# A change to a kernel

A Trainium2 kernel in Tile. Each change is traced through the code before it is run; then its result is given, and at the end why.

## The inputs

From the reference program:

~~~python
D_MODEL = 1024
BATCH = 1
SEQ = 512
DEPTH = 2
EPS = 1e-6
DA_HEADS = 8
DA_QK_DIM = 64
DA_V_DIM = 2 * DA_QK_DIM
DA_WIDTH = DA_HEADS * DA_V_DIM
Q_BLOCK = 128
ML_HEADS = 4
ML_QK_DIM = 128
ML_V_DIM = 256
ML_WIDTH = ML_HEADS * ML_V_DIM
ML_CHUNK = 128
CONV_WIDTH = 4
SG_GROUPS = 8
SG_CHUNK = 128
SG_WIDTH = 2 * D_MODEL
SG_GROUP_DIM = SG_WIDTH // SG_GROUPS
EVEN_SIZES = (
    DA_HEADS * 2 * DA_QK_DIM,
    DA_HEADS * 2 * DA_QK_DIM,
    DA_WIDTH,
    DA_WIDTH,
    2 * ML_HEADS * ML_QK_DIM,
    ML_WIDTH,
    ML_HEADS,
    ML_HEADS,
    ML_WIDTH,
    ML_WIDTH,
)
EVEN_IN = sum(EVEN_SIZES)
ODD_SIZES = (SG_WIDTH, SG_WIDTH, SG_WIDTH)
ODD_IN = sum(ODD_SIZES)
kernel_name = "hybrid_diffattn_mlstm_gmlp_block"
_drawn_inputs = setup_inputs
def setup_inputs(seed: int = 0) -> dict:
    key = jax.random.key(seed)
    ks = jax.random.split(key, 24)
    f32 = jnp.float32
    def nrm(k, shape, scale):
        return jax.random.normal(k, shape, f32) * scale
    def gain(k, n):
        return 1.0 + 0.05 * jax.random.normal(k, (n,), f32)
    return {
        "x": nrm(ks[0], (BATCH, SEQ, D_MODEL), 1.0),
        "l0_pre_g": gain(ks[1], D_MODEL),
        "l0_w_in": nrm(ks[2], (D_MODEL, EVEN_IN), D_MODEL ** -0.5),
        "l0_b_igate": nrm(ks[3], (ML_HEADS,), 0.1),
        "l0_b_fgate": 3.0 + nrm(ks[4], (ML_HEADS,), 0.5),
        "l0_conv_w": nrm(ks[5], (CONV_WIDTH, 2 * ML_HEADS * ML_QK_DIM), CONV_WIDTH ** -0.5),
        "l0_conv_b": nrm(ks[6], (2 * ML_HEADS * ML_QK_DIM,), 0.02),
        "l0_lambda_q1": nrm(ks[7], (DA_QK_DIM,), 0.1),
        "l0_lambda_k1": nrm(ks[8], (DA_QK_DIM,), 0.1),
        "l0_lambda_q2": nrm(ks[9], (DA_QK_DIM,), 0.1),
        "l0_lambda_k2": nrm(ks[10], (DA_QK_DIM,), 0.1),
        "l0_da_head_g": gain(ks[11], DA_V_DIM),
        "l0_ml_head_g": gain(ks[12], ML_V_DIM),
        "l0_w_out": nrm(ks[13], (DA_WIDTH + ML_WIDTH, D_MODEL), (DA_WIDTH + ML_WIDTH) ** -0.5),
        "l0_post_g": gain(ks[14], D_MODEL),
        "l1_pre_g": gain(ks[15], D_MODEL),
        "l1_w_in": nrm(ks[16], (D_MODEL, ODD_IN), D_MODEL ** -0.5),
        "l1_sg_norm_g": gain(ks[17], SG_WIDTH),
        "l1_w_spatial": nrm(ks[18], (SG_GROUPS, SG_CHUNK, SG_CHUNK), SG_CHUNK ** -0.5),
        "l1_b_spatial": 1.0 + nrm(ks[19], (SG_GROUPS, SG_CHUNK), 0.1),
        "l1_w_out": nrm(ks[20], (SG_WIDTH, D_MODEL), SG_WIDTH ** -0.5),
        "l1_post_g": gain(ks[21], D_MODEL),
    }
def setup_inputs(seed=0):
    import zlib
    import numpy as np
    out = dict(_drawn_inputs(seed))
    spreads = {}
    factors = {'l0_b_igate': 64.0,
     'l0_conv_b': 4.158,
     'l0_lambda_k1': 22.8,
     'l0_lambda_q2': 24.028,
     'l0_lambda_k2': 41.591,
     'l1_sg_norm_g': 3.481,
     'l0_lambda_q1': 8.0}
    for name, (base, spread) in spreads.items():
        noise = np.random.default_rng([zlib.crc32(name.encode()), seed]).standard_normal(out[name].shape)
        drawn = base * np.exp(spread * noise) if base else spread * noise
        out[name] = __import__('jax').numpy.asarray(drawn.astype(out[name].dtype))
    for name, factor in factors.items():
        out[name] = (out[name] * factor).astype(out[name].dtype)
    return out
~~~

## The kernel

This version passes the check below. Parts that the changes do not touch are left out, as marked.

~~~python
from concourse import bass as _bass
from concourse import mybir as _my
from concourse.masks import make_identity
F32 = _my.dt.float32
F32R = _my.dt.float32r
BF16 = _my.dt.bfloat16
AF = _my.ActivationFunctionType
ALU = _my.AluOpType
AX = _my.AxisListType
P = 128
T = 512
NT = T // P
# ... lines 13 to 43 left out
def hybrid_kernel(tc, x, pre_g0, w_in0, b_ig, b_fg, conv_w, conv_b, lq1, lk1, lq2, lk2,
# ... lines 45 to 51 left out
    with ExitStack() as ctx:
        big = ctx.enter_context(tc.tile_pool(name="big", bufs=1))
        wk = ctx.enter_context(tc.tile_pool(name="wk", bufs=1))
        ps = ctx.enter_context(tc.tile_pool(name="ps", bufs=1, space=PSUM))
        dr = ctx.enter_context(tc.tile_pool(name="dr", bufs=1, space=_bass.MemoryType.DRAM))
        def slot(tag, name, dtype=F32, shape=(P, 4, 512)):
            return big.tile(list(shape), dtype, name=name, tag=tag)
# ... lines 59 to 66 left out
        nc.gpsimd.affine_select(out=tri, in_=tri, pattern=[[-1, P]], compare_op=ALU.is_ge,
                                fill=NEG, base=0, channel_multiplier=1)
# ... lines 69 to 72 left out
        def rstd_of(dst, ssum, n, k):
            nc.vector.tensor_scalar(dst, ssum, 1.0 / n, EPS, ALU.mult, ALU.add)
            nc.gpsimd.tensor_tensor(dst, dst, mhalf[:, :k], ALU.pow)
        rows = wk.tile([P, P], F32, name="rows", tag="sz", bufs=2)
        v8 = lambda a, k: a.rearrange("(k p) -> k p", k=k)
        q8 = slot("Q8", "q8")
        gb0 = q8[:, 0:2, :].rearrange("p a b -> p (a b)")
        p8 = slot("P8", "p8")
# ... lines 81 to 87 left out
        xs = [slot("B0", "x01"), slot("B1", "x23")]
        raw0 = [slot("A0", "raw03"), slot("A1", "raw47")]
# ... lines 90 to 110 left out
        warm = wk.tile([P, 512], BF16, name="warm", tag="sz", bufs=2)
        nc.vector.memset(warm, 0.0)
        wps = pst("t", "wps")
        def warm_up(n):
            for _ in range(n):
# ... lines 116 to 142 left out
        groups = []
        STREAM = ([(u, n) for u, (_, _, ks) in enumerate(UNITS) for n in range(len(ks))]
                  + [(len(UNITS) + g, n) for g in range(len(GROUPS)) for n in range(28)])
        on_pool, h_on_dve = set(), H_DVE
        pieces = {}
        state = {"next": 0, "raw": None, "unit": 0, "pair": None}
        def load_raw(u, n):
# ... lines 150 to 153 left out
            raw = wk.tile([P, 2, 512], F32, name=f"raw{u}_{n}", tag="raw", bufs=3)
# ... lines 155 to 157 left out
        def new_pair(nm):
            return [wk.tile([P, 2, 512], F32R, name=f"{w}{nm}", tag=w, bufs=WB // 2)
                    for w in ("wh", "wl")]
        def split_next():
# ... lines 162 to 165 left out
            if u >= len(UNITS):
                if n % 2 == 0:
                    groups[u - len(UNITS)].item(n // 2)
# ... lines 169 to 172 left out
            if n % 2 == 0:
                state["pair"] = new_pair(f"{u}_{n}")
# ... lines 175 to 179 left out
            eng = nc.gpsimd if (u, n) in on_pool else nc.vector
            eng.tensor_tensor(wl, raw[:, n % 2, :], wh, ALU.subtract)
            pieces[u, n] = (wh, wl)
        def need(g):
            while state["next"] < min(g, len(STREAM)):
                split_next()
        clock = {"t": 0, "due": [], "next": 0, "quiet": False}
        bg = []
        def later(dt, fn, soft=False):
            clock["due"].append((clock["t"] + dt, fn, soft))
# ... lines 190 to 199 left out
        class Unit:
            def __init__(self, kind, ah, al):
# ... lines 202 to 205 left out
                self.base = STREAM.index((self.u, 0))
                self.outs = None
            def mm(self, i, n, ms=(0, 1, 2)):
                need(self.base + n + 1)
                if self.outs is None:
                    self.outs = [ps.tile([P, 512], F32, name=f"pj{self.u}_{m}", tag="pj", bufs=4)
# ... lines 212 to 225 left out
        def project(kind, ah, al, consumer, tail=2, quiet=None, before_tail=None):
            un = Unit(kind, ah, al)
            nk = len(un.ks)
            for n in range(0, nk - tail, 2):
                for i in range(4):
                    un.mm(i, n)
                    un.mm(i, n + 1)
                    if i % 2 == 0:
                        need(min(un.base + n + AHEAD + i // 2, un.base + max(n + AHEAD, nk) + 9))
            if quiet is not None:
                for i in range(4):
                    clock["quiet"] = i >= QS
                    un.mm(i, nk - 2)
                    if i % 2 == 0:
                        need(un.base + nk - 2 + AHEAD + i // 2)
# ... lines 241 to 243 left out
            if before_tail is not None:
                before_tail()
            for i in range(4):
                for n in range(nk - tail, nk):
                    un.mm(i, n)
                    if tail > 2:
                        need(un.base + nk - tail + 8 + (i > 1) + (n - nk + tail if i == 3 else 0))
                if tail == 2 and i % 2 == 0:
                    need(un.base + nk - 2 + AHEAD + i // 2)
                consumer(i, un.outs[i])
            clock["quiet"] = False
        def norm_transpose(i, xns, hT, lT, hf, nm):
            b = pst("s", f"xnT{i}{hf}_{nm}")
# ... lines 257 to 259 left out
            src = b[:].rearrange("p (k t) -> p k t", k=4)
            nc.scalar.copy(o_h, src)
            nc.vector.tensor_tensor(lT[hf][:, :, i * P:(i + 1) * P], src, o_h, ALU.subtract)
        def sumsq(dst, src, n=512):
            junk = wk.tile([P, 1024], BF16, name="junk", tag="junk", bufs=1)
            nc.scalar.activation(junk[:, :n], src, AF.Square, accum_out=dst)
        hT = [slot(f"H{k}", f"hT{k}", F32R) for k in range(2)]
        lT = [slot(f"H{k + 2}", f"lT{k}", F32R) for k in range(2)]
# ... lines 268 to 288 left out
        def scale0(i, rs, xn=None, hfs=(0, 1)):
            if xn is None:
# ... lines 291 to 297 left out
        def new_mv(p):
            t = slot(f"W{p}", f"mv{p}", F32, (P, 4, 2, 258))
# ... lines 300 to 314 left out
        need(1)
# ... lines 316 to 318 left out
        need(2)
# ... lines 320 to 322 left out
        need(4)
# ... lines 324 to 329 left out
        need(5)
        un0.mm(1, 0)
        norm_transpose(0, xns[0], hT, lT, 1, 0)
        need(6)
# ... lines 334 to 336 left out
        need(7)
        un0.mm(1, 3)
        need(8)
# ... lines 340 to 356 left out
        need(un0.base + 9)
        for i in (2, 3):
            for n in range(8):
# ... lines 360 to 364 left out
                if i == 3:
                    need(un0.base + 8 + n - 1)
            c0_(i, un0.outs[i])
        other_cols()
        N0 = slot("N0", "n0misc", F32, (P, 2048))
# ... lines 370 to 374 left out
        lv = wk.tile([P, 4, 64], F32, name="lv", tag="sz", bufs=2)
# ... lines 376 to 381 left out
        nMb = slot("B0", "nMb")
# ... lines 383 to 388 left out
        def gates():
            wifs = wk.tile([P, 8, 16], F32R, name="wifs")
            nc.scalar.copy(wifs[:, :, 0:8], wif)
            nc.vector.tensor_tensor(wifs[:, :, 8:16], wif, wifs[:, :, 0:8], ALU.subtract)
# ... lines 393 to 408 left out
            for dst, o in ((gi, 0), (xf, 4)):
                nc.vector.tensor_tensor(dst[:].rearrange("p (c h) -> p c h", c=4),
# ... lines 411 to 429 left out
            nc.vector.scalar_tensor_tensor(lf, xf, 0.0, acc, ALU.min, ALU.subtract)
            ldot = st(2, "ldot")
            for n in range(2):
                nc.vector.tensor_tensor(lv[:, 2 * n, :], lv[:, 2 * n, :], lv[:, 2 * n + 1, :],
                                        ALU.mult)
                nc.vector.tensor_reduce(ldot[:, n:n + 1], lv[:, 2 * n, :], axis=AX.X, op=ALU.add)
            nc.scalar.activation(ldot, ldot, AF.Exp)
            nc.vector.tensor_scalar(nlam, ldot[:, 1:2], ldot[:, 0:1], -LAM_INIT, ALU.subtract, ALU.add)
# ... lines 438 to 445 left out
            nc.vector.tensor_tensor(rr, igr, bcum, ALU.subtract)
# ... lines 447 to 471 left out
            nc.vector.tensor_tensor(decay, mpb[:, 0:16], mpb[:, 16:32], ALU.subtract)
            nc.scalar.activation(decay, decay, AF.Exp)
            nc.vector.tensor_scalar(negM, cm, mpb[:16, 32:33], -1.0, ALU.max, ALU.mult)
            nc.vector.tensor_tensor(lenm, negM, bcum, ALU.subtract)
# ... lines 476 to 485 left out
            nc.vector.tensor_tensor(wcol, rcol, mpb[:, 16:32], ALU.subtract)
# ... lines 487 to 499 left out
        mq = slot("M0", "mq")
        mk = slot("M1", "mk")
        xp = slot("W1", "xp", F32, (P, 4, 516))
# ... lines 503 to 505 left out
        def conv(dst, blk0):
            for i in range(4):
# ... lines 508 to 513 left out
                nc.scalar.activation(dst[:, i, :], t, AF.Silu, bias=col(C_CB + b))
# ... lines 515 to 533 left out
        def ml_a(c, h):
# ... lines 535 to 538 left out
            nm = nMb[:, c, h * P:(h + 1) * P]
# ... lines 540 to 542 left out
            nc.vector.tensor_scalar(mt[:, 0, :], nm, rcol[:, j:j + 1], 0.0,
                                    ALU.add, ALU.min)
            nc.scalar.activation(mt[:, 0, :], mt[:, 0, :], AF.Exp)
            nc.gpsimd.affine_select(out=mt[:, 1, :], in_=mt[:, 0, :], pattern=[[1, P]],
                                    compare_op=ALU.is_ge, fill=0.0, base=0, channel_multiplier=-1)
            if c > 0:
                nc.scalar.activation(mt[:, 2, :], nm, AF.Exp, bias=mpb[:, j:j + 1])
# ... lines 550 to 589 left out
        def copy_consumer(dst, scale=None):
            def f(i, o):
                if scale is None:
                    nc.scalar.copy(dst[:, i, :], o)
                else:
                    nc.scalar.activation(dst[:, i, :], o, AF.Copy, scale=scale)
            return f
        def da_v(p):
            dv[p] = slot(("V0", "M0")[p], f"dv{p}")
            project("nat", ah0, al0, copy_consumer(dv[p]))
        LO, HI = slice(0, 64), slice(64, 128)
        def da_k(p, tags):
            def f(i, o):
                if i == 0:
                    if p == 1:
                        drain(ga0)
                    dk[p] = [slot(t, f"{n}{p}", F32R) for t, n in zip(tags, ("ka", "kb", "kla", "klb"))]
# ... lines 607 to 611 left out
                nc.vector.tensor_tensor(kla[LO, i, :], o[LO, :], ka[LO, i, :], ALU.subtract)
                nc.vector.tensor_tensor(klb[HI, i, :], o[HI, :], kb[HI, i, :], ALU.subtract)
# ... lines 614 to 616 left out
        def da_q(p, tags):
            qa, qb = (slot(t, f"{n}{p}", F32R) for t, n in zip(tags, ("qa", "qb")))
            dq[p] = (qa, qb)
            def f(i, o):
                nc.scalar.activation(qa[LO, i, :], o[LO, :], AF.Copy, scale=0.125)
                nc.scalar.activation(qb[HI, i, :], o[HI, :], AF.Copy, scale=0.125)
                nc.vector.scalar_tensor_tensor(qa[HI, i, :], o[LO, :], 0.125, qa[LO, i, :],
                                               ALU.mult, ALU.subtract)
                nc.vector.scalar_tensor_tensor(qb[LO, i, :], o[HI, :], 0.125, qb[HI, i, :],
                                               ALU.mult, ALU.subtract)
            project("tr", ah0, al0, f)
        def att_a(p, h, i):
            nk = (i + 1) * P
            nm = f"{p}{h}{i}"
            if i == 3:
                r0s[p, h] = wk.tile([P, 4], F32, name=f"r0{p}{h}", tag="r0", bufs=3)
            sm = st(4, f"sm{nm}")
            nmx = st(2, f"nm{nm}")
            pr = half("p")
            n2 = max(nk, 256)
            for c in range(2):
                s = pst("s", f"sc{nm}{c}")
# ... lines 639 to 644 left out
                nc.vector.reduce_max(nmx[:, c:c + 1], s[:, :nk], axis=AX.X, negate=True)
                nc.scalar.activation(pr[:, c, :nk], s[:, :nk], AF.Exp, bias=nmx[:, c:c + 1],
                                     accum_out=sm[:, c:c + 1])
            return pr, sm, nk, r0s[p, h][:, i:i + 1]
        def att_a2(pr, sm, nk, r0):
# ... lines 650 to 653 left out
            nc.vector.scalar_tensor_tensor(pr[:, 0, :nk], pr[:, 1, :nk], sm[:, 3:4], pr[:, 0, :nk],
                                           ALU.mult, ALU.add)
        def att_b(p, h, i, pr):
            nk = (i + 1) * P
            nm = f"{p}{h}{i}"
            tp = pst("t", f"at{nm}")
            for kb in range(i + 1):
                nc.tensor.transpose(tp[:, kb * P:(kb + 1) * P], pr[:, 0, kb * P:(kb + 1) * P], ident)
# ... lines 662 to 673 left out
        def head_norm(p, h):
# ... lines 675 to 680 left out
            nc.vector.tensor_reduce(am, od, axis=AX.X, op=ALU.max, apply_absolute_value=True)
# ... lines 682 to 705 left out
        def attention(p):
            items = [(h, i) for h in range(4) for i in (3, 2, 1, 0)]
            pr, aT, todo = {}, {}, set()
            def second(n):
                if n in todo:
                    todo.remove(n)
                    att_a2(*pr[n])
            for n in range(len(items) + 3):
                if 0 <= n - 3 < len(items):
                    att_c(p, *items[n - 3], aT.pop(n - 3))
                    if items[n - 3][1] == 0:
                        g = head_norm(p, items[n - 3][0])
                        next(g)
                        for dt in HN:
                            later(dt, lambda g=g: next(g), SOFT)
                if 0 <= n - 2 < len(items):
                    second(n - 2)
                    aT[n - 2] = att_b(p, *items[n - 2], pr.pop(n - 2)[0])
                if n < len(items):
                    pr[n] = att_a(p, *items[n])
                    todo.add(n)
                    later(3, lambda n=n: second(n))
                yield ATT[p][items[n][1]] if n < len(items) else 4
        yh, yl = {}, {}
        def transpose_y(e, srcs, g, dst_h, dst_l):
# ... lines 731 to 734 left out
            nc.vector.scalar_tensor_tensor(dst_l, b, g, dst_h, ALU.mult, ALU.subtract)
        def da_z(p, slots):
            def f(i, o):
                sz = wk.tile([P, 512], F32, name=f"dz{p}{i}", tag="sz", bufs=2)
                nc.scalar.activation(sz, o, AF.Silu)
                nc.gpsimd.tensor_tensor(dv[p][:, i, :], dv[p][:, i, :], sz, ALU.mult)
            project("nat", ah0, al0, f, quiet=AF.Silu)
            def g():
                yield YW
                yh[p] = slot(slots[0], f"yh{p}", F32R)
                yl[p] = slot(slots[1], f"yl{p}", F32R)
# ... lines 746 to 751 left out
        def ml_o(p):
            ss = wk.tile([P, 4, 2], F32, name=f"mss{p}")
            def f(i, o):
                sz = wk.tile([P, 512], F32, name=f"mo{p}{i}", tag="sz", bufs=2)
                nc.scalar.activation(sz, o, AF.Sigmoid)
                nc.gpsimd.tensor_tensor(mv[p][:, i, :, 0:256], mv[p][:, i, :, 0:256],
                                        sz[:].rearrange("p (h d) -> p h d", h=2), ALU.mult)
# ... lines 759 to 763 left out
                for h in range(2):
                    later(SQ[p][0] + SQ[p][1] * (2 * i + h), lambda h=h: square(h), SOFT2)
            project("nat", ah0, al0, f, quiet=AF.Sigmoid)
            mrs[p] = ss
        def ml_z(p, slots):
            def f(i, o):
                sz = wk.tile([P, 512], F32, name=f"mz{p}{i}", tag="sz", bufs=2)
                nc.scalar.activation(sz, o, AF.Silu)
                for h in range(2):
                    v = mv[p][:, i, h, 0:256]
                    nc.vector.scalar_tensor_tensor(v, v, mrs[p][:, i, h:h + 1],
                                                   sz[:, h * 256:(h + 1) * 256], ALU.mult, ALU.mult)
            project("nat", ah0, al0, f, quiet=AF.Silu)
            def g():
                yield YW
                yh[2 + p] = slot(slots[0], f"yh{2 + p}", F32R)
                yl[2 + p] = slot(slots[1], f"yl{2 + p}", F32R)
# ... lines 781 to 805 left out
        drain(ga1)
        bg.append(da_z(1, ("B0", "B1")))
        h1t = []
        def h1(i, hf):
            return h1t[i // 2][:, 2 * (i % 2) + hf, :]
        def load_h1():
            for t, n in (("W1", "h1a"), ("M0", "h1b")):
                h1t.append(slot(t, n))
                for i in range(2):
                    r0 = (2 * len(h1t) - 2 + i) * P
                    nc.gpsimd.dma_start(h1t[-1][:, 2 * i:2 * i + 2, :],
                                        x[r0:r0 + P, :].rearrange("p (h d) -> p h d", h=2))
            yield
        bg.append(load_h1())
        h1d = dr.tile([T, D], F32, name="h1d")
        gs = slot("Q8", "gains")
        gb = gs[:, 0:2, :].rearrange("p a b -> p (a b)")
        nc.gpsimd.dma_start(gb, post_g0.partition_broadcast(P))
        for hf in range(2):
            nc.gpsimd.dma_start(gs[:, 2 + hf, :],
                                pre_g1[hf * 512:(hf + 1) * 512].partition_broadcast(P))
        y0 = slot("N0", "y0")
        y1 = slot("P8", "y1")
        sp = wk.tile([P, 4, 2], F32, name="sp0")
        U_, S_ = {}, {}
        XT = dict(B11="A0", B21="A1", B12="V1", B22="M1", U2="B0")
# ... lines 832 to 839 stand in the diff
            d = S_[nm] = new_split(nm)
            nc.scalar.copy(d[:, 0], src)
            (nc.gpsimd if pool else nc.vector).tensor_tensor(d[:, 1], src, d[:, 0], ALU.subtract)
        class Group:
# ... lines 844 to 901 stand in the diff
                for n, ph in enumerate(self.order):
                    S = S_[ACT_[ph]]
                    start = ph in ("P1", "P6", "Q5")
                    byt = self.g == 0 and ph == "P6"
# ... lines 906 to 912 stand in the diff
                            k = 2 * pr + kk
                            sh, sl_ = S[:, 0, k, :], S[:, 1, k, :]
                            if kind == "nat":
                                x_ = slice(q * P, (q + 1) * P)
                                ops = ((sh[:, x_], wh[:, kk, :]), (sh[:, x_], wl[:, kk, :]),
                                       (sl_[:, x_], wh[:, kk, :]))
                                for m, (l, r) in enumerate(ops):
                                    nc.tensor.matmul(o, lhsT=l, rhs=r,
                                                     start=(start and k == 0 and m == 0),
                                                     stop=(k == 3 and m == 2), skip_group_check=True)
                            else:
                                for f in range(2):
                                    x_ = slice((2 * q + f) * P, (2 * q + f + 1) * P)
                                    ops = ((wh[:, kk, x_], sh), (wh[:, kk, x_], sl_),
                                           (wl[:, kk, x_], sh))
                                    for m, (l, r) in enumerate(ops):
                                        nc.tensor.matmul(o[:, f * 256:(f + 1) * 256], lhsT=l, rhs=r,
                                                         start=(start and k == 0 and m == 0 and f == 0),
                                                         stop=(k == 3 and m == 2),
                                                         skip_group_check=True)
                            tick()
                        if pr == 1:
                            hook(ph, q, o)
        def new_su(g):
            return [wk.tile([P, 2, 512], F32, name=f"{n}{g}", tag="raw", bufs=3)
# ... lines 938 to 946 stand in the diff
                    nc.vector.tensor_tensor(o, o, s1[:, q, :], ALU.add)
                    nc.scalar.copy(u2[:, q, :], o)
                elif ph == "P2":
# ... lines 950 to 969 stand in the diff
        Af = [slot("H0", "Af0"), slot("H1", "Af1")]
        def turned(i, xn, hf):
            b = pst("s", f"xnT{i}{hf}_1")
            for k in range(4):
                nc.tensor.transpose(b[:, k * P:(k + 1) * P], xn[:, hf, k * P:(k + 1) * P], ident)
            return b[:].rearrange("p (k t) -> p k t", k=4)
        def split_tile(nm, t, src):
            if t == 0:
                S_[nm] = new_split(nm)
            d = S_[nm]
            ts_ = slice(t * P, (t + 1) * P)
            nc.scalar.copy(d[:, 0, :, ts_], src)
            nc.vector.tensor_tensor(d[:, 1, :, ts_], src, d[:, 0, :, ts_], ALU.subtract)
        tmp = {}
        def blocks_of(i, xn):
            t = i % 2
            ts_ = slice(i * P, (i + 1) * P)
            t0 = slice(t * P, (t + 1) * P)
            sub = lambda d, a, b: nc.vector.tensor_tensor(d, a, b, ALU.subtract)
            if i < 2:
                for hf in range(2):
                    def f(hf=hf):
                        src = turned(i, xn, hf)
                        dst = Af[hf][:, :, ts_]
                        nc.scalar.copy(dst, src)
                        split_tile(("A11", "A12")[hf], t, dst)
                    later(R3[i] + hf, f)
# ... lines 997 to 999 left out
            later(R3[i], f0)
            def f1():
                src = turned(i, xn, 1)
                if t == 0:
                    tmp["S1"] = slot("P8", "S1f", F32, (P, 4, 256))
                    tmp["S2"] = slot("W1", "S2f", F32, (P, 4, 256))
                sub(tmp["S1"][:, :, t0], Af[0][:, :, ts_], src)
                sub(tmp["S2"][:, :, t0], tmp["S1"][:, :, t0], Af[0][:, :, t0])
                nc.scalar.copy(Af[1][:, :, ts_], src)
                split_tile("S2", t, tmp["S2"][:, :, t0])
                if t == 1:
                    later(4, lambda: split_block("S1", tmp["S1"]))
                    def s3():
                        nc.vector.tensor_tensor(Af[0][:, :, 256:512], Af[0][:, :, 0:256],
                                                Af[0][:, :, 256:512], ALU.subtract)
# ... lines 1015 to 1019 left out
                    later(8, s3)
                    later(14, lambda: split_block("A22", Af[1][:, :, 256:512]))
                    later(20, s4)
            later(R3[i] + 1, f1)
        def next_norm(i):
            ss = st(1, f"ts_{i}")
            both = h1t[i // 2][:, 2 * (i % 2):2 * (i % 2) + 2, :]
            sumsq(ss, both.rearrange("p h d -> p (h d)"), 1024)
            rs = st(1, f"rs{i}_b")
            rstd_of(rs, ss, D, 1)
            def f():
                xn = wk.tile([P, 2, 512], F32, name=f"xn{i}_b", tag="mt", bufs=2)
                for hf in range(2):
                    nc.vector.scalar_tensor_tensor(xn[:, hf, :], h1(i, hf), rs, gs[:, 2 + hf, :],
                                                   ALU.mult, ALU.mult)
                nc.scalar.dma_start(h1d[i * P:(i + 1) * P, :].rearrange("p (h d) -> p h d", h=2), both)
                blocks_of(i, xn)
            later(R2[i], f)
        def f0(i, o):
            sumsq(sp[:, i, 0:1], o)
            nc.vector.tensor_scalar(sp[:, i, 0:1], sp[:, i, 0:1], 1.0 / D, EPS, ALU.mult, ALU.add)
            nc.vector.tensor_tensor(y0[:, i, :], o, gb[:, 0:512], ALU.mult)
        def f1(i, o):
            sumsq(sp[:, i, 1:2], o)
            rs = st(1, f"pr0{i}")
            nc.vector.tensor_scalar(rs, sp[:, i, 1:2], 1.0 / D, sp[:, i, 0:1], ALU.mult, ALU.add)
            nc.gpsimd.tensor_tensor(rs, rs, mhalf[:, :1], ALU.pow)
            nc.vector.tensor_tensor(y1[:, i, :], o, gb[:, 512:1024], ALU.mult)
            def residual():
                for hf, src in ((0, y0), (1, y1)):
                    nc.vector.scalar_tensor_tensor(h1(i, hf), src[:, i, :], rs, h1(i, hf),
                                                   ALU.mult, ALU.add)
                later(RS, lambda: next_norm(i))
            later(R1, residual)
# ... lines 1054 to 1059 stand in the diff
        sv = wk.tile([P, 4, 4], F32, name="sv")
        rv = wk.tile([P, 4], F32, name="rv")
        sw = {}
        def spatial_loads():
            wmT, bsp = (wk.tile([P, 8, P], F32, name=n, tag="mt", bufs=2) for n in ("wmT", "bsp"))
            sw["wmT"], sw["bsp"] = wmT, bsp
            nc.gpsimd.dma_start(bsp[:].rearrange("p g t -> p (g t)"),
                                b_sp.rearrange("g t -> (g t)").partition_broadcast(P))
            for q in range(2):
                spatial_weights(q)
        def spatial_weights(q):
            wr = wk.tile([P, 4, P], F32, name=f"wr{q}", tag="sz", bufs=2)
            nc.gpsimd.dma_start(wr, w_sp[4 * q:4 * q + 4].rearrange("g t s -> t g s"))
            def turn():
                b = pst("t", f"wT{q}")
                for g in range(4):
                    nc.tensor.transpose(b[:, g * P:(g + 1) * P], wr[:, g, :], ident)
                half = sw["wmT"][:, 4 * q:4 * q + 4, :]
                nc.vector.tensor_copy(half, b[:].rearrange("p (g t) -> p g t", g=4))
                nc.gpsimd.affine_select(out=half, in_=half, pattern=[[0, 4], [1, P]],
                                        compare_op=ALU.is_ge, fill=0.0, base=0,
                                        channel_multiplier=-1)
            later(24 + 4 * q, turn)
        banks = [[ps.tile([P, 512], F32, name=f"bank{s}{q}", tag="pj", bufs=4) for q in range(2)]
                 for s in range(2)]
        both = lambda g: (banks[g % 2], banks[1 - g % 2])
        v1 = [None] * 4
        VT = ("Q8", "W1", "H0", "H1")
        BLK = {"C11": (0, 0), "C12": (0, 1), "C21": (1, 0), "C22": (1, 1)}
        def v_group(m):
            def done(c, q, o):
                t, n = BLK[c]
                j, i = 2 * m + n, 2 * t + q
                if v1[j] is None:
                    v1[j] = slot(VT[j], f"v1_{j}")
                nc.scalar.activation(v1[j][:, i, :], o, AF.Gelu_apprx_tanh)
                sumsq(sv[:, i, j:j + 1], v1[j][:, i, :])
            groups[m].run("nat", both(m), combine(m, done))
        nc.scalar.preload_act_table(AF.Gelu_apprx_tanh)
# ... lines 1099 to 1101 left out
        nc.vector.tensor_reduce(rv, sv, axis=AX.X, op=ALU.add)
# ... lines 1103 to 1106 left out
        y1T = []
        YT = ("M0", "Q8", "W1", "H0")
        def mix(j, f):
# ... lines 1110 to 1114 left out
            if f == 0:
                y1T.append(slot(YT[j], f"y1T{j}"))
            nc.vector.scalar_tensor_tensor(
                y1T[j][:, f, :].rearrange("p (c t) -> p c t", c=4),
                s[:].rearrange("p (c t) -> p c t", c=4), col(C_SG + 4 * j + f),
                sw["bsp"][:, g, :].unsqueeze(1).to_broadcast([P, 4, P]), ALU.mult, ALU.add)
        def chunk_steps(c):
            y = y1T[2 * c:2 * c + 2]
            A11, A21 = (y[0][:, :, n * 256:(n + 1) * 256] for n in range(2))
            A12, A22 = (y[1][:, :, n * 256:(n + 1) * 256] for n in range(2))
            tt = lambda d, a, b, op: nc.vector.tensor_tensor(d, a, b, op)
            return dict(A11=lambda: split_block("A11", A11), A12=lambda: split_block("A12", A12),
                        A22=lambda: split_block("A22", A22),
                        s1=lambda: tt(A22, A21, A22, ALU.subtract),
                        s3=lambda: tt(A21, A11, A21, ALU.subtract),
                        s2=lambda: tt(A11, A22, A11, ALU.subtract),
                        S2=lambda: split_block("S2", A11), S3=lambda: split_block("S3", A21),
                        s4=lambda: tt(A12, A12, A11, ALU.add),
                        S1=lambda: split_block("S1", A22), S4=lambda: split_block("S4", A12))
        def prepare(c, ph, q):
            if q == 0 or ph not in ("P1", "P2", "Q4"):
                return
            s = chunk_steps(c)
            if ph == "P1":
                later(1, s["A11"])
            elif ph == "P2":
                later(1, s["A12"])
            else:
                for dt, n in ((1, "A22"), (2, "s1"), (4, "s3"), (5, "s2"), (7, "S2"), (11, "S3"),
                              (14, "s4"), (17, "S1"), (22, "S4")):
                    later(dt, s[n])
# ... lines 1146 to 1173 stand in the diff
                later(26, lambda: scale_v(j + 1))
            inner = combine(g, done)
            def hook(ph, q, o):
                inner(ph, q, o)
                if j == 3:
                    prepare(0, ph, q)
            groups[g].run("tr", both(g), hook)
        for j in range(4):
            uz_group(j)
        gb1 = wk.tile([P, D], F32, name="gb1", tag="mt", bufs=2)
        nc.gpsimd.dma_start(gb1, post_g1.partition_broadcast(P))
        part = {}
        def ca_of(c, q):
            t, n = {"C11": ("ca", 0), "C22": ("ca", 2), "C21": ("cb", 0), "C12": ("cb", 2)}[c]
            if t not in part:
                part[t] = slot({"ca": "H1", "cb": "M0"}[t], t)
            return part[t][:, n + q, :]
# ... lines 1191 to 1196 stand in the diff
                elif ph == "P6":
                    nc.vector.tensor_tensor(o, o, s1[:, q, :], ALU.add)
                    nc.scalar.copy(u2[:, q, :], o)
                elif ph == "P2":
# ... lines 1201 to 1208 stand in the diff
                    nc.vector.tensor_tensor(ca_of("C12", q), o, u2[:, q, :], ALU.subtract)
                prepare(1, ph, q)
            groups[g].run("nat", both(g), hook)
        h1n = {}
        def load_back(t):
            h1n[t] = slot(("W1", "Q8")[t], f"h1n{t}")
            for q in range(2):
                r0 = (2 * t + q) * P
                nc.sync.dma_start(h1n[t][:, 2 * q:2 * q + 2, :],
                                  h1d[r0:r0 + P, :].rearrange("p (h d) -> p h d", h=2))
# ... lines 1219 to 1224 stand in the diff
                i = 2 * t + q
                sumsq(sq[:, i, n:n + 1], y)
                mul.tensor_tensor(y, y, gb1[:, n * 512:(n + 1) * 512], ALU.mult)
            def finish_token(t, q, y0_, y1_):
                i = 2 * t + q
                rs = st(1, f"pr1{i}")
                nc.vector.tensor_tensor(rs, sq[:, i, 0:1], sq[:, i, 1:2], ALU.add)
                rstd_of(rs, rs, D, 1)
                for hf, y in ((0, y0_), (1, y1_)):
                    h = h1n[t][:, 2 * q + hf, :]
                    nc.vector.scalar_tensor_tensor(h, y, rs, h, ALU.mult, ALU.add)
                    (nc.sync, nc.scalar)[hf].dma_start(out[i * P:(i + 1) * P, hf * 512:hf * 512 + 512], h)
            def hook(ph, q, o):
                if ph == "P1":
                    nc.scalar.copy(s1[:, q, :], o)
                elif ph == "P6":
                    nc.vector.tensor_tensor(o, o, s1[:, q, :], ALU.add)
                    nc.vector.tensor_tensor(u2[:, q, :], o, ca_of("C12", q), ALU.subtract)
# ... lines 1243 to 1255 stand in the diff
                    value("C21", q, y, nc.vector)
                    finish_token(1, q, y, u3[:, q, :])
                else:
                    y = u2[:, q, :]
                    nc.vector.tensor_tensor(y, o, y, ALU.subtract)
                    value("C12", q, y, nc.vector)
                    finish_token(0, q, ca_of("C11", q), y)
            later(26, lambda: load_back(1))
            later(30, lambda: load_back(0))
            groups[g].run("nat", both(g), hook)
        chunk0()
        chunk1()
_INS = ['x', 'l0_pre_g', 'l0_w_in', 'l0_b_igate', 'l0_b_fgate', 'l0_conv_w', 'l0_conv_b',
        'l0_lambda_q1', 'l0_lambda_k1', 'l0_lambda_q2', 'l0_lambda_k2', 'l0_da_head_g',
        'l0_ml_head_g', 'l0_w_out', 'l0_post_g', 'l1_pre_g', 'l1_w_in', 'l1_sg_norm_g',
        'l1_w_spatial', 'l1_b_spatial', 'l1_w_out', 'l1_post_g']
_OUTS = [((1, 512, 1024), 'float32')]
def kernel(**inputs):
    import numpy as _np
    import concourse.bacc as _bacc
    import concourse.tile as _tile
    from concourse import mybir as _mybir
    from concourse.bass_utils import run_bass_kernel_spmd as _run
    nc = _bacc.Bacc("TRN2", target_bir_lowering=False, num_devices=1)
    arrays, args = {}, []
    for name in _INS:
        a = _np.ascontiguousarray(inputs[name])
        arrays[f"in_{name}_dram"] = a
        args.append(nc.dram_tensor(f"in_{name}_dram", a.shape, _mybir.dt.from_np(a.dtype), kind="ExternalInput").ap())
    for i, (shape, dtype) in enumerate(_OUTS):
        dt = _mybir.dt.from_np(_np.dtype(dtype))
        args.append(nc.dram_tensor(f"out_{i}_dram", shape, dt, kind="ExternalOutput").ap())
# ... lines 1288 to 1293 left out
    got = tuple(r.results[0][f"out_{i}_dram"] for i in range(len(_OUTS)))
    return got[0]
~~~

## The check

Each version is built for the chip and then run in the instruction-level simulator with its race detector on. The run must end, and the outputs must be finite and agree with the reference within bounds. A version can fail by a data race, a semaphore race, a deadlock, NaN or inf, wrong values, a read of memory that it has not written, or a refusal by the build. The simulator fills memory that was never written with NaN and refuses most reads of bytes that still belong to an earlier tile. Tile gives a tile its slot at its first write; tiles of one tag take their slots in the order in which the code first writes them, while other ready work may be reordered; a deadlock over slots is found when the kernel is built.

## Change 1, to the kernel above

~~~diff
--- before.py
+++ after.py
@@ -832,8 +832,7 @@
         ST = dict(A11="H2", A12="H3", A22="V0", S1="N0", S2="W0", S3="B1", S4="P8")
         SRC = dict(P1="B11", P6="U2", P2="B21", P7="B12", Q5="B11", Q4="U2", Q3="B22")
         ACT_ = dict(P1="A11", P6="S2", P2="A12", P7="S3", Q5="S1", Q4="A22", Q3="S4")
-        ORDER = ("P1", "P6", "P2", "P7", "Q5", "Q4", "Q3")
-        ORDER0 = ("P1", "P2", "P6", "Q5", "P7", "Q4", "Q3")
+        ORDER = ("P1", "P2", "P6", "Q5", "P7", "Q4", "Q3")
         def new_split(nm):
             return slot(ST[nm], f"{nm}s", F32R, (P, 2, 4, 256))
         def split_block(nm, src, pool=False):
@@ -844,58 +843,49 @@
             def __init__(self, g):
                 self.g = g
                 self.w, self.r0, self.c0, self.c1 = GROUPS[g]
-                self.order = ORDER0 if g == 0 else ORDER
+                self.order = ORDER
                 self.X, self.tags, self.W = {}, None, {}
                 self.base = STREAM.index((len(UNITS) + g, 0))
                 self.added = set()
-            def load(self, nm):
-                if nm in self.X or self.tags is None:
-                    return
-                t = self.X[nm] = slot(self.tags[nm], f"{nm}_{self.g}")
+            def block(self, nm):
                 r = self.r0 + (512 if nm[1] == "2" else 0)
                 c = self.c1 if nm[2] == "2" else self.c0
-                nc.sync.dma_start(t, self.w[r:r + 512, c:c + 512].rearrange("(k p) n -> p k n", p=P))
-            def add(self, eng, dst, a, b, pr):
-                if (dst, pr) in self.added:
-                    return
-                self.added.add((dst, pr))
-                if dst == "U2" and "U2" not in self.X:
-                    self.X["U2"] = slot(self.tags["U2"], f"U2_{self.g}")
-                at = lambda n: self.X[n][:, 2 * pr:2 * pr + 2, :]
-                out_ = {"U1": "B11", "U3": "B12", "U4": "U2"}.get(dst, dst)
-                eng.tensor_tensor(at(out_), at(a), at(b), ALU.add)
+                return self.w[r:r + 512, c:c + 512].rearrange("(k p) n -> p k n", p=P)
+            def load(self, nm):
+                if nm not in self.X:
+                    self.X[nm] = slot(self.tags[nm], f"{nm}_{self.g}")
+                    nc.sync.dma_start(self.X[nm], self.block(nm))
+            def add(self, dst, nm):
+                nc.gpsimd.dma_start(self.X[dst], self.block(nm), accum_op=ALU.add)
             def item(self, m):
                 ph, pr = self.order[m // 2], m % 2
-                nxt = groups[self.g + 1] if self.g + 1 < len(groups) else None
+                at = lambda n: self.X[n][:, 2 * pr:2 * pr + 2, :]
                 if ph == "P6":
-                    self.add(nc.vector, "U1", "B11", "B12", pr)
-                    self.add(nc.vector, "U2", "B11", "B22", pr)
-                elif ph == "P7":
-                    self.add(nc.vector, "U3", "B12", "B22", pr)
-                elif ph == "Q4":
-                    self.add(nc.vector, "U4", "U2", "B21", pr)
-                src = self.X[SRC[ph]][:, 2 * pr:2 * pr + 2, :]
+                    if pr == 0:
+                        self.X["U2"] = slot(self.tags["U2"], f"U2_{self.g}")
+                    nc.vector.tensor_tensor(at("U2"), at("B11"), at("B22"), ALU.add)
+                src = at(SRC[ph])
                 wh, wl = self.W[ph, pr] = new_pair(f"g{self.g}{ph}{pr}")
                 nc.scalar.copy(wh, src)
                 nc.vector.tensor_tensor(wl, src, wh, ALU.subtract)
-                if ph == "P1" and self.g > 0:
-                    self.add(nc.gpsimd, "U1", "B11", "B12", pr)
+                if pr == 0:
+                    return
+                if ph == "P1":
+                    self.add("B11", "B12")
                 if ph == "P6":
-                    self.add(nc.gpsimd, "U3", "B12", "B22", pr)
+                    self.add("U2", "B21")
+                if self.g + 1 == len(groups):
+                    return
+                nxt, t = groups[self.g + 1], self.tags
+                nxt.tags = dict(B11=t["B11"], B12=t["B12"], B22=t["B21"], B21=t["U2"], U2=t["B22"])
                 if ph == "Q5":
-                    self.add(nc.gpsimd, "U4", "U2", "B21", pr)
-                if pr == 1 and nxt is not None:
-                    t = self.tags
-                    if nxt.tags is None:
-                        nxt.tags = dict(B11=t["B12"], B12=t["B11"], B22=t["B21"], B21=t["U2"],
-                                        U2=t["B22"])
-                    if ph == "P7":
-                        nxt.load("B11")
-                    if ph == "Q5":
-                        nxt.load("B12")
-                    if ph == "Q4":
-                        nxt.load("B22")
-                        nxt.load("B21")
+                    nxt.load("B11")
+                if ph == "P7":
+                    nxt.load("B12")
+                    nxt.add("B12", "B22")
+                if ph == "Q4":
+                    nxt.load("B22")
+                    nxt.load("B21")
             def run(self, kind, banks, hook):
                 a, b = banks
                 at = dict(P1=a, P2=a, Q5=a, Q3=a, P6=b, P7=b, Q4=b)
@@ -906,7 +896,7 @@
                     seq = ([(q, pr) for q in range(2) for pr in range(2)] if byt else
                            [(q, pr) for pr in range(2) for q in range(2)])
                     for q, pr in seq:
-                        need(self.base + 2 * (2 * n + pr + 3) + 2)
+                        need(self.base + 2 * (2 * n + pr + 3 + q) + 2)
                         wh, wl = self.W[ph, pr]
                         o = at[ph][q]
                         for kk in range(2):
@@ -938,9 +928,8 @@
                     for n in ("s1_", "u2_", "u3_")]
         def combine(g, done):
             s1, u2, u3 = new_su(g)
-            seen = set()
+            q5 = {}
             def hook(ph, q, o):
-                seen.add((ph, q))
                 if ph == "P1":
                     nc.scalar.copy(s1[:, q, :], o)
                 elif ph == "P6":
@@ -950,20 +939,15 @@
                     done("C11", q, o)
                 elif ph == "P7":
                     nc.scalar.copy(u3[:, q, :], o)
-                    if ("Q5", q) in seen:
-                        nc.vector.tensor_tensor(u3[:, q, :], hook.a[q], u3[:, q, :], ALU.subtract)
-                        done("C22", q, u3[:, q, :])
+                    nc.vector.tensor_tensor(u3[:, q, :], q5[q], u3[:, q, :], ALU.subtract)
+                    done("C22", q, u3[:, q, :])
                 elif ph == "Q5":
-                    hook.a[q] = o
-                    if ("P7", q) in seen:
-                        nc.vector.tensor_tensor(u3[:, q, :], o, u3[:, q, :], ALU.subtract)
-                        done("C22", q, u3[:, q, :])
+                    q5[q] = o
                 elif ph == "Q4":
                     done("C21", q, o)
                 else:
                     nc.vector.tensor_tensor(u2[:, q, :], o, u2[:, q, :], ALU.subtract)
                     done("C12", q, u2[:, q, :])
-            hook.a = [None, None]
             return hook
         groups.extend(Group(g) for g in range(len(GROUPS)))
         groups[0].tags = XT
@@ -1054,6 +1038,7 @@
         def first_loads():
             for nm in ("B11", "B21", "B12", "B22"):
                 groups[0].load(nm)
+            groups[0].add("B12", "B22")
         ah, al = lambda k: yh[k // 4][:, k % 4, :], lambda k: yl[k // 4][:, k % 4, :]
         project("nat", ah, al, f0)
         project("nat", ah, al, f1, tail=TAIL[0], before_tail=first_loads)
@@ -1146,28 +1131,33 @@
         def uz_group(j):
             g = 2 + j
             wait = []
-            def times(c, q, o, fn, eng):
+            def times(c, q, o, fn):
                 t = BLK[c][0]
                 sz = wk.tile([P, 512], F32, name=f"sz{j}{c}{q}", tag="sz", bufs=2)
                 nc.scalar.activation(sz, o, fn)
-                y = y1T[j][:, 2 * q:2 * q + 2, t * 256:(t + 1) * 256]
-                eng.tensor_tensor(y, y, sz[:].rearrange("p (f t) -> p f t", f=2), ALU.mult)
+                def mul():
+                    y = y1T[j][:, 2 * q:2 * q + 2, t * 256:(t + 1) * 256]
+                    nc.vector.tensor_tensor(y, y, sz[:].rearrange("p (f t) -> p f t", f=2), ALU.mult)
+                if c == "C11":
+                    later(6 if j == 0 else 1, mul)
+                else:
+                    mul()
             def done(c, q, o):
                 if c in ("C11", "C21"):
-                    times(c, q, o, AF.Gelu_apprx_tanh, nc.gpsimd)
+                    times(c, q, o, AF.Gelu_apprx_tanh)
                 elif c == "C22":
                     wait.append((q, o))
                 else:
-                    times(c, q, o, AF.Silu, nc.vector)
+                    times(c, q, o, AF.Silu)
                 if c == "C21" and q == 1:
                     nc.scalar.preload_act_table(AF.Silu)
                     for q_, o_ in wait:
-                        times("C22", q_, o_, AF.Silu, nc.vector)
+                        times("C22", q_, o_, AF.Silu)
                 if c == "C12" and q == 1 and j < 3:
                     nc.scalar.preload_act_table(AF.Gelu_apprx_tanh)
             if j == 0:
                 scale_v(0)
-            t0 = 9 if j == 0 else 4
+            t0 = 9 if j == 0 else 3
             for f in range(4):
                 later(t0 + 3 * f, lambda f=f: mix(j, f))
             if j < 3:
@@ -1191,6 +1181,7 @@
         def chunk0():
             g = 6
             s1, u2, u3 = new_su(g)
+            q5 = {}
             def hook(ph, q, o):
                 if ph == "P1":
                     nc.scalar.copy(s1[:, q, :], o)
@@ -1201,8 +1192,9 @@
                     nc.scalar.copy(ca_of("C11", q), o)
                 elif ph == "P7":
                     nc.scalar.copy(u3[:, q, :], o)
+                    nc.vector.tensor_tensor(ca_of("C22", q), q5[q], u3[:, q, :], ALU.subtract)
                 elif ph == "Q5":
-                    nc.vector.tensor_tensor(ca_of("C22", q), o, u3[:, q, :], ALU.subtract)
+                    q5[q] = o
                 elif ph == "Q4":
                     nc.scalar.copy(ca_of("C21", q), o)
                 else:
@@ -1219,6 +1211,7 @@
         def chunk1():
             g = 7
             s1, u2, u3 = new_su(g)
+            q5 = {}
             sq = wk.tile([P, 4, 2], F32, name="sp1")
             def value(c, q, y, mul):
                 t, n = BLK[c]
@@ -1243,13 +1236,14 @@
                 elif ph == "P2":
                     y = ca_of("C11", q)
                     nc.vector.tensor_tensor(y, y, o, ALU.add)
-                    value("C11", q, y, nc.gpsimd)
+                    value("C11", q, y, nc.vector)
                 elif ph == "P7":
-                    nc.vector.tensor_tensor(u3[:, q, :], o, ca_of("C22", q), ALU.subtract)
+                    y = u3[:, q, :]
+                    nc.vector.tensor_tensor(y, o, ca_of("C22", q), ALU.subtract)
+                    nc.vector.tensor_tensor(y, q5[q], y, ALU.subtract)
+                    value("C22", q, y, nc.vector)
                 elif ph == "Q5":
-                    y = u3[:, q, :]
-                    nc.vector.tensor_tensor(y, o, y, ALU.subtract)
-                    value("C22", q, y, nc.gpsimd)
+                    q5[q] = o
                 elif ph == "Q4":
                     y = ca_of("C21", q)
                     nc.vector.tensor_tensor(y, y, o, ALU.add)
~~~

### Trace

1. The diff, in order.
 - ORDER0 becomes the only order: P1, P2, P6, Q5, P7, Q4, Q3.
 - `Group.load/add/item`: U1, U3 and U4 are now built by accumulating DMAs from DRAM on gpsimd. Next-group tags become B11→B11, B12→B12, B22→B21, B21→U2, U2→B22.
 - `run`: the `need` bound gains `+ q` (tags wh/wl).
 - `combine`, `chunk0`, `chunk1`: Q5 only keeps its bank in `q5`, and P7 forms C22.
 - `first_loads` adds B22 into B12.
 - `times`: the C11 multiply is deferred by 6 or 1 ticks (tag sz), eng is always vector, and t0 goes 4→3.
 - `chunk1`: two `value` calls move to vector.

2. Algebra of the weight blocks. The old code had U1=B11+B12, U2=U1+B22, U3=B12+B22, U4=U2+B21. In the new code B12 holds B12+B22 from load time. After P1 pr 1, `self.add("B11","B12")` takes the original B12 from DRAM through `self.block(nm)`, not the modified tile, so B11 = U1. P6 writes `at("U2") = at("B11") + at("B22")` = U2 for each half. After P6 pr 1, U2 += B21 gives U4. SRC reads B11 at Q5 (U1), B12 at P7 (U3), U2 at Q4 (U4) and B22 at Q3. All match.

3. Does the whole-tile DMA at pr 1 overtake a reader? For P1, both halves' `nc.scalar.copy(wh, src)` and subtract precede the add in program order, so each is a tracked write-after-read. For U2, both halves are written and read before its add. B12 is loaded on sync, then accumulated on gpsimd. The Trainium skill's DMA page warns that an accumulate reads its destination and writes it later, so the earlier DMA's semaphore must be waited for. The accumulate writes the same bytes as the load, so Tile draws that edge, and the P7 reads wait on it too. Accumulate is issued from gpsimd (SWDGE), which the same page requires. Both sides are fp32, with no cast, no PSUM, and partitions in dim 0 of the SBUF side. Nothing blocks it.

4. Slots of the rotated tags, each bufs=1. Could a new tile be first written before an old access in program order?
 - nxt B11 is loaded at Q5 pr 1; old B11 is last read by that item's top lines.
 - nxt B12 at P7 pr 1; old B12 last read there.
 - nxt B22 takes the B21 tag at Q4; old B21 was last read at P2, because U4 now draws from DRAM.
 - nxt B21 takes the U2 tag at Q4 pr 1, after the last U2 read.
 - nxt U2 takes the B22 tag at its own P6 item 4; old B22 is last read at item 13 of the group before.
 The five names A0, A1, V1, M1, B0 are absent from ST, VT, YT, `ca_of` and `load_back`. For group 0, U2 takes B0 (yh[1]) at item 4, the same position ORDER0 gave, and the projection's lookahead is not edited. The cycle does not arise.

5. Lookahead and names. In the last phase, n=6, pr=1, q=1: need(base+2*(12+1+3+1)+2) = base+36, so the next group's items 0 to 3 run (P1, P2). They use nxt B11 (loaded at Q5) and B21 (loaded at Q4), both there. The next P6 item is not reached. For the last group, `need` is capped by len(STREAM) and `item` returns early.

6. The wh/wl pairs: does `+ q` ask for one too many? WB's value is in omitted lines, so a bound must come from the passing code. Old group 0, P6 (n=2, `byt`): at q=0, pr=1 need covers item 2n+pr+3=8, while item 4 is still read later by q=1, pr=0. Items 4..8 are live, five pairs, so five buffers are likely. New, ordinary seq: at q=1, pr=0 it covers 2n+4 with 2n still unread by q=1: five. At q=1, pr=1: 2n+5 with 2n+1 live: five. New byt: q=0, pr=1 gives 4..8; q=1, pr=0 also 4..8; q=1, pr=1 gives 5..9. The maximum stays five.

7. PSUM. Bank a: P1 start, s1 copy, P2 adds, C11 read, Q5 start, Q3 adds. Bank b: P6 start, vector adds s1, Q5 elsewhere, P7 adds, Q4 adds. The PSUM page of the Trainium skill says vector writes do not change the has_written bits, so P7 still adds onto the vector sum. `q5[q]` is read in the P7 hook, emitted before Q3 matmuls reach bank a, so the read is of Q5 alone. Each subtraction has one PSUM operand and one SBUF operand. With two q values in separate banks, no start clears the other's bits.

8. C22 forms. chunk0: q5 − u3, as before. chunk1: u3 = P7 sum − ca, then q5 − u3, equal to the old o − u3. `finish_token(1)` at Q4 reads u3 after P7; its h1n is loaded at tick 26, and Q4 begins at tick 40. In uz, `wait` holds both C22 entries before Q4's q=1 uses them.

9. Raw-tag tiles (bufs 3), first written in order s1, u2, u3, s1'. s1 ends at P6, u2 at Q3, u3 at Q4 or with finish_token; s1', u2', u3' come at P1, P6, P7 of the next group, each later than the matching end.

10. C11 deferral. With eight ticks a phase, P2's hooks fall at ticks 14 (q=0) and 16 (q=1). j>0: mix at 3, 6, 9, 12; multiplies at 15 and 17, so rows 0..3 are written first. j=0: mix at 9, 12, 15, 18; multiplies at 20 and 22. Without the delay q=0 would have met an unwritten row 1 or a stale order only where mix was late; with these numbers it is written. sz (bufs 2): the pair is freed by tick 22, and the next visible sz write is at Q4, ticks 46 and 48. mix's and scale_v's hidden lines, and the hidden body of `tick`, cannot be checked further.

11. `prepare` with the new order. A11 is resplit after P1 and A12 after P2, each past its only use. After Q4: S2 +7, S3 +11, S1 +17 follow P6, P7, Q5; S4 +22 falls 14 ticks into the next group, past Q3. The next P6, Q5, P7, Q3 start at about +24, +32, +40, +56, so each split precedes its reader. v1_2 in H0 is now first written at group 1's P2; the last Af0 work feeds S3, which group 0's P7 has already consumed. `ca` in H1 is first written at tick 14 of group 6, after mix(3, 3) in group 5.

12. Weighing. No fault was met. The riskiest new access is the accumulating DMA into B11 and U2 beside vector and scalar readers; it is closed by the program order in `item` and the tracked overlap of whole tiles. The next is the pair count, likely met, since the old byt phase already had five live. The forecast is a pass, with residual doubt in omitted scheduling lines.

Verdict before the run: it passes the check (chance of passing: 86 in 100).

### Result

The version passed the check. It also gave the right result on a Trainium2 chip.

## Why change 1 passed

A near version read memory that it had not written, or went out of bounds:

~~~text
RuntimeError: Attempt to read data for sbuf tensor y1T0_5662 (id: 733) accessed memory that's potentially conflicting with
  - h1b_4444 (line 58, 
~~~

From that version to this one (the hunks that bear on the fault; 6 others are left out):

~~~diff
--- before.py
+++ after.py
@@ -1138,26 +1132,31 @@
             g = 2 + j
             wait = []
-            def times(c, q, o, fn, eng):
+            def times(c, q, o, fn):
                 t = BLK[c][0]
                 sz = wk.tile([P, 512], F32, name=f"sz{j}{c}{q}", tag="sz", bufs=2)
                 nc.scalar.activation(sz, o, fn)
-                y = y1T[j][:, 2 * q:2 * q + 2, t * 256:(t + 1) * 256]
-                eng.tensor_tensor(y, y, sz[:].rearrange("p (f t) -> p f t", f=2), ALU.mult)
+                def mul():
+                    y = y1T[j][:, 2 * q:2 * q + 2, t * 256:(t + 1) * 256]
+                    nc.vector.tensor_tensor(y, y, sz[:].rearrange("p (f t) -> p f t", f=2), ALU.mult)
+                if c == "C11":
+                    later(6 if j == 0 else 1, mul)
+                else:
+                    mul()
             def done(c, q, o):
                 if c in ("C11", "C21"):
-                    times(c, q, o, AF.Gelu_apprx_tanh, nc.vector)
+                    times(c, q, o, AF.Gelu_apprx_tanh)
                 elif c == "C22":
                     wait.append((q, o))
                 else:
-                    times(c, q, o, AF.Silu, nc.vector)
+                    times(c, q, o, AF.Silu)
                 if c == "C21" and q == 1:
                     nc.scalar.preload_act_table(AF.Silu)
                     for q_, o_ in wait:
-                        times("C22", q_, o_, AF.Silu, nc.vector)
+                        times("C22", q_, o_, AF.Silu)
                 if c == "C12" and q == 1 and j < 3:
                     nc.scalar.preload_act_table(AF.Gelu_apprx_tanh)
             if j == 0:
                 scale_v(0)
-            t0 = 9 if j == 0 else 4
+            t0 = 9 if j == 0 else 3
             for f in range(4):
                 later(t0 + 3 * f, lambda f=f: mix(j, f))
@@ -1193,6 +1193,7 @@
                 elif ph == "P7":
                     nc.scalar.copy(u3[:, q, :], o)
+                    nc.vector.tensor_tensor(ca_of("C22", q), q5[q], u3[:, q, :], ALU.subtract)
                 elif ph == "Q5":
-                    nc.vector.tensor_tensor(ca_of("C22", q), o, u3[:, q, :], ALU.subtract)
+                    q5[q] = o
                 elif ph == "Q4":
                     nc.scalar.copy(ca_of("C21", q), o)
~~~

The weak spot is the C11 multiply of `uz_group(0)`. `mix(0, f)` first writes rows 0 to 3 of `y1T0` at ticks 9, 12, 15 and 18, because `t0 = 9 if j == 0`. A phase makes 8 `tick()` calls. In the old order P2 was third, so its hooks fell at ticks 22 and 24, after every mix. In the new order P2 is second, and they fall at 14 and 16.

The near version multiplied at once. At tick 14 (q=0) rows 0 and 1 were written, but at tick 16 (q=1) the multiply read rows 2 and 3, and row 3 was due at 18. `y1T0` takes tag `M0`, last held by `h1b`, which is the pair the message names: bytes of an earlier tile. The exact row is inferred from the ticks.

Here `later(6 if j == 0 else 1, mul)` moves the multiplies to about 20 and 22, after 18. For j>0 the mixes end at 12 and the multiplies come at 15 and 17.

A later fault of the near version, not run: the Q5 hook of `chunk0` read `u3` before P7 wrote it. Here P7 reads `q5[q]`, whose bank Q3 has not yet touched.

The rule, from the message and the code, is that a row must be written under its own tile before it is read.

The trace in hindsight. Step 10 decided it: it compared mix ticks 9 to 18 with multiplies at 20 and 22. One statement there is false: "Without the delay q=0 would have met an unwritten row 1". Row 1 is mixed at 12, before the q=0 hook at 14; it is q=1, at 16, that would meet unwritten row 3, due at 18. Recounting steps 5, 6 and 11 gives the printed numbers: need to base+36, five live pairs, readers at +24, +32, +40 and +56. Step 6 did not have the unprinted `WB`: that the passing code already had five pairs live in its `byt` phase makes five buffers likely but does not prove them. Step 10 rested on the unprinted body of `tick` and the left-out lines of `mix`; the result agrees with both steps. Steps 7 and 8 close the moved Q5 and P7 reads.

To carry over. When phases of a kernel are reordered while other work is scheduled by fixed tick delays, recount for each consumer the tick at which it reads every row against the tick at which the delayed writer first writes it, taking the first group and the last row separately.
